# A change to a kernel

A Trainium2 kernel in raw Bass. Each change is traced through the code before it is run; then its result is given, and at the end why.

## The inputs

From the reference program:

~~~python
D_MODEL = 1024
BATCH = 1
SEQ = 512
DEPTH = 2
PLE_DIM = 256
N_EVEN = (DEPTH + 1) // 2
N_ODD = DEPTH // 2
A_WIDTH = D_MODEL // 2
A_GROUPS = 4
A_GROUP_DIM = A_WIDTH // A_GROUPS
A_CHUNK = 128
B_HEADS = 4
B_HEAD_DIM = (D_MODEL // 2) // B_HEADS
B_WIDTH = B_HEADS * B_HEAD_DIM
B_CONV = 4
B_CHUNK = 64
C_HEADS = 8
C_HEAD_DIM = D_MODEL // (2 * C_HEADS)
C_VALUE_DIM = 2 * C_HEAD_DIM
Q_BLOCK = 128
D_FF = 4 * D_MODEL
EVEN_IN = 2 * A_WIDTH + 4 * B_WIDTH + 2 * B_HEADS
NORM_EPS = 1e-6
RES_SCALE = 0.5
N_MIXERS = 2
N_GLA = (DEPTH + 1) // 2
N_NSA = DEPTH // 2
ROPE_THETA = 10000.0
NEG = -1e30
BIG = 1e9
GLA_HEADS = 4
GLA_DK = D_MODEL // 2 // GLA_HEADS
GLA_DV = D_MODEL // GLA_HEADS
GLA_QK = GLA_HEADS * GLA_DK
GLA_V = GLA_HEADS * GLA_DV
GLA_GATE_RANK = 16
GLA_GATE_NORMALIZER = 16.0
GLA_CHUNK = 64
GLA_IN = 2 * GLA_QK + GLA_V + GLA_GATE_RANK + GLA_V
NSA_HEADS = 16
NSA_GROUPS = 4
NSA_HPG = NSA_HEADS // NSA_GROUPS
NSA_DH = D_MODEL // NSA_HEADS
CMP_BLOCK = 32
def setup_inputs(seed=0):
    out = dict(first_inputs(seed))
    for name, value in second_inputs(seed + 1).items():
        if name != "x":
            out[name + "_2"] = value
    return out
def setup_inputs(seed=0):
    import zlib
    import numpy as np
    out = dict(_drawn_inputs(seed))
    spreads = {}
    factors = {'ln_ple': 3.231,
     'gla_b_gk_2': 8.0,
     'nsa_b_gate_2': 8.0,
     'nsa_pe_k_2': 52.506,
     'nsa_pe_v_2': 6.289}
    for name, (base, spread) in spreads.items():
        noise = np.random.default_rng([zlib.crc32(name.encode()), seed]).standard_normal(out[name].shape)
        drawn = base * np.exp(spread * noise) if base else spread * noise
        out[name] = __import__('jax').numpy.asarray(drawn.astype(out[name].dtype))
    for name, factor in factors.items():
        out[name] = (out[name] * factor).astype(out[name].dtype)
    return out
~~~

## The kernel

This version passes the check below. Parts that the changes do not touch are left out, as marked.

~~~python
import math
from contextlib import ExitStack
import numpy as np
import concourse.bass as bass
from concourse import mybir
F32 = mybir.dt.float32
I32 = mybir.dt.int32
U32 = mybir.dt.uint32
FR = mybir.dt.float32r
BF = mybir.dt.bfloat16
ALU = mybir.AluOpType
ACT = mybir.ActivationFunctionType
# ... lines 13 to 16 left out
C_ID, C_ONE, C_U, C_EPS, C_LNQ = 0, 128, 256, 384, 385
# ... lines 18 to 37 left out
        at = G_LM + 64 * (k - 1) if k else G_L0T
# ... lines 39 to 72 left out
        def up(q):
            F(I["w_mlp1"][i], 1024 * q, 1024 * q + 1024)
# ... lines 75 to 124 left out
    def wait_ge(self, *a, **k):
        return self
# ... lines 127 to 132 left out
    def wait_ge(self, sem, n):
        if sem is not None and self.seen.get(sem.name, 0) < n:
            self.seen[sem.name] = n
            self.do.wait_ge(sem, n)
# ... lines 137 to 147 left out
    def up(self, name, *event, by=1):
        self.n[name] = self.n.get(name, 0) + by
        if event:
            self.put(event, name, self.n[name])
        return self.sem(name), by
# ... lines 153 to 155 left out
    def at(self, *event):
        if not self.known:
            return None, 0
        name, n = self.value[event]
        return self.sem(name), n
# ... lines 161 to 169 left out
        self.next, self.fills, self.kept = 0, [0] * 8, set()
# ... lines 171 to 189 left out
    def full(self, *job):
        b, n = self.where.get(job, (0, 1))
        return self.book.sem(f"bank{b}_full"), n
    def read(self, *job):
        return self.book.sem(f"bank{self.where[job][0]}_read"), 1
    def free(self, *job):
        b, n = self.where.get(job, (0, 1))
        return self.book.sem(f"bank{b}_read"), n
EVEN, MLP0, PLE0, ODD, MLP1, PLE1, GLA, NSA = range(8)
TILES = (0, 1, 2, 3), (3, 2, 1, 0)
# ... lines 200 to 204 left out
def turns():
    out = []
    def norm(n):
        out.extend(((("nt", n, t, h), ("xl", n, t, h)) for t in range(4) for h in range(2)))
# ... lines 209 to 212 left out
    def out_norm(i, n):
        for t in TILES[i]:
            squared(i, 0, t)
# ... lines 216 to 222 stand in the diff
    out.extend((("row", w, n), ("full", "row", w, n)) for w in "gb" for n in range(4))
# ... lines 224 to 227 left out
    norm(MLP0)
    mlp(0)
    norm(PLE0)
    norm(ODD)
# ... lines 232 to 259 left out
def bass_decoder_pair(nc, I, K, out):
    with ExitStack() as ctx:
# ... lines 262 to 264 left out
        ps = Banks(book)
        up, at, now = book.up, book.at, book.now
        H = sb("H", [128, 4, 1024])
# ... lines 268 to 273 left out
        with nc.sbuf_tensor("HP", [128, 2, 2, 8, 512], FR) as HP:
            pass
        with nc.sbuf_tensor("PP0", [128, 20480], F32):
            with nc.sbuf_tensor("PP", [128, 2, 2, 512], FR) as PP:
# ... lines 278 to 282 left out
        CB = sb("CB", [128, C_N])
# ... lines 284 to 291 left out
        LNQC = CB[:, C_LNQ:C_LNQ + 1]
        ONEC = CB[:, C_ONE:C_ONE + 1]
# ... lines 294 to 320 left out
        def bank(*job):
            return PS[ps.where[job][0]]
        def tt(x, o, a, b, op):
            return x.do.tensor_tensor(o, a, b, op)
# ... lines 325 to 330 left out
        def act(a, o, i, func, **kw):
            if func in (ACT.Ln, ACT.Exp):
                if a.table != "ln_exp":
                    a.do.preload_act_table_set("natural_log_exp_and_others")
                a.table = "ln_exp"
            elif func not in (ACT.Square, ACT.Copy, ACT.Abs, ACT.Relu):
                a.table = func
            return a.do.activation(o, i, func, **kw)
        def step(x, instruction):
            instruction.then_inc(*up(x.name + "_step"))
            x.wait_ge(*now(x.name + "_step"))
# ... lines 342 to 348 left out
        first_part = {}
# ... lines 350 to 373 left out
        def act_weights(a, upto):
            while a.made <= upto and a.made < len(parts):
                j = a.made
                r, hi, _ = part_views(j)
                a.wait_ge(*at("raw", parts[j][0]))
                if j >= NS_:
                    a.wait_ge(*at("used", j - NS_))
                a.do.copy(hi, r).then_inc(*up("w_hi", "w_hi", j))
                a.made += 1
        def dve_weights(v, upto):
            while v.made <= upto and v.made < len(parts):
                j = v.made
                r, hi, lo = part_views(j)
                v.wait_ge(*at("w_hi", j))
                tt(v, lo, r, hi.bitcast(F32), ALU.subtract).then_inc(*up("w_lo", "w", j))
                u, i, n = parts[j]
                if i == n - 1:
                    book.same(("raw_split", u), ("w", j))
                v.made += 1
# ... lines 393 to 409 left out
        def several(p, job, items, bank=None):
# ... lines 411 to 415 left out
        def turned(p, job, items, bank=None):
# ... lines 417 to 419 left out
                m = p.do.transpose(o, i, IDT[0:i.shape[0], 0:i.shape[0]])
# ... lines 421 to 429 stand in the diff
            bank = ps.take(*job, keep=kept, bank=bank)
# ... lines 431 to 433 left out
            for i, (l, r) in enumerate(pairs):
# ... lines 435 to 440 left out
                if (before + i + 1) % count == 0:
# ... lines 442 to 448 stand in the diff
            p.wait_ge(*ps.empty(*job))
# ... lines 450 to 453 left out
        def feats_first(p, jobs, n, kinds="FFF", mid=()):
            mid = list(mid)
            got = [part(p, kind) for kind in kinds]
            bs = [ps.take(*job) for job in jobs]
# ... lines 458 to 464 stand in the diff
                    m = chain(p, PS[b][0:hi.shape[2], c],
                              three(lambda k: (hi[:, k, :], lo[:, k, :]), lambda k: xs_feat(k, c), 8))
                    if half:
                        m.then_inc(*ps.filled(*job))
                        book.put(("used", j), f"bank{b}_full", ps.where[job][1])
                        first_part[job] = j
# ... lines 471 to 477 stand in the diff
            j = 0
            while j < n_parts:
                n = min(3, n_parts) if (head and j == 0) or (tail and j == n_parts - min(3, n_parts)) else 1
                got = [part(p, kind) for _ in range(n)]
                if j == 0:
                    first_part[tag] = got[0][0]
                for t in tiles:
                    job = (*tag, t)
                    o = bank(*job)
                    c = slice(128 * t, 128 * t + 128)
                    for i, (w, hi, lo) in enumerate(got):
                        kk, N = hi.shape[1], hi.shape[2]
                        done = j + i == n_parts - 1
                        if j + i == 0:
                            p.wait_ge(*ps.empty(*job))
                        p.wait_ge(*at("w", w))
                        ready(p, j + i, t)
                        m = chain(p, o[:, 0:N], three(lambda k: (xs[0][:, kk * (j + i) + k, c], xs[1][:, kk * (j + i) + k, c]),
                                                      lambda k: (hi[:, k, :], lo[:, k, :]), kk), j + i == 0, done)
                        if done:
                            m.then_inc(*ps.filled(*job))
                            ps.drop(*job)
                            if t == tiles[3]:
# ... lines 501 to 506 stand in the diff
                        after(t)
# ... lines 508 to 514 stand in the diff
                return at("x", t)
            if n in (MLP0, MLP1):
                return ps.free("eo" if n == MLP0 else "oo", 1, t)
            if n in (PLE0, PLE1):
                return ps.free("down", n // 4, 3, 1, t)
            if n in (ODD, GLA):
                return at("h_ple", n // 6, 1, t)
# ... lines 522 to 533 left out
        def act_half(a, n, t):
            a.wait_ge(*h_half_at(n, t))
            act(a, XN[:, t % 2, 0:512], H[:, t, 0:512], ACT.Square, accum_out=ss(t)).then_inc(
                *up("half_squared", "half_squared", n, t))
        def dve_half(v, n, t):
            v.wait_ge(*at("half_squared", n, t))
            ts(v, rs(t), ss(t), 1.0 / 1024, EPS, ALU.mult, ALU.add).then_inc(*up("half_mean", "half_mean", n, t))
        def act_scale(a, n, t):
            x = XN[:, t % 2, :]
            a.wait_ge(*h_at(n, t))
            if t >= 2:
                a.wait_ge(*ps.full("nt", n, t - 2, 1))
            if n in HALVED:
                a.wait_ge(*at("half_mean", n, t))
                step(a, act(a, x[:, 512:1024], H[:, t, 512:1024], ACT.Square, accum_out=ss(t)))
                step(a, act(a, rs(t), ss(t), ACT.Ln, scale=1.0 / 1024, bias=rs(t)))
            else:
                step(a, act(a, x, H[:, t, :], ACT.Square, accum_out=ss(t)))
                step(a, act(a, rs(t), ss(t), ACT.Ln, scale=1.0 / 1024, bias=EPSC))
            act(a, rs(t), rs(t), ACT.Exp, scale=-0.5).then_inc(*up("rms", "rms", n, t))
            a.wait_ge(*at("rms", n, t))
            act(a, x[:, 0:512], H[:, t, 0:512], ACT.Copy, scale=rs(t)).then_inc(*up("xn_first", "xn", n, t, 0))
        def dve_scale(v, n, t):
            v.wait_ge(*at("rms", n, t))
            v.wait_ge(*h_at(n, t))
            ts(v, XN[:, t % 2, 512:1024], H[:, t, 512:1024], rs(t), None, ALU.mult).then_inc(
                *up("xn_second", "xn", n, t, 1))
        def pe_turn(p, n, t):
            for h in range(2):
                p.wait_ge(*at("xn", n, t, h))
                turned(p, ("nt", n, t, h), lambda b: [
                    (b[:, 128 * c:128 * c + 128], XN[:, t % 2, 512 * h + 128 * c:512 * h + 128 * c + 128])
                    for c in range(4)])
        def act_turn(a, n, t):
            for h in range(2):
# ... lines 569 to 584 stand in the diff
            x.wait_ge(*at("x_hi", n, t, h))
            hi = XH[:, 4 * h:4 * h + 4, 128 * t:128 * t + 128]
            tt(x, XL[:, 4 * h:4 * h + 4, 128 * t:128 * t + 128], tm("nt", n, t, h).rearrange("p (c n) -> p c n", c=4),
               hi.bitcast(F32), ALU.subtract).then_inc(*up("x_lo_pool" if x.name == "pool" else "x_lo", "xl", n, t, h))
# ... lines 589 to 618 stand in the diff
                p.wait_ge(*at("hid_lo", l, q, 7))
            return ready
        def pe_mlp(p, l):
            n = (MLP0, MLP1)[l]
# ... lines 623 to 629 stand in the diff
                last = q == 3
                toks(p, ("down", l, q, c), hid_ready(l, q), xs=(HP[:, q % 2, 0], HP[:, q % 2, 1]), tail=last and c == 1,
                     after=(lambda t: pe_ready(p, n + 1, t)) if last and c else None)
# ... lines 633 to 643 left out
        def act_mlp(a, l):
# ... lines 645 to 656 left out
            def down(q, c):
                j = first_part["down", l, q, c]
                if q < 3 or c == 0:
                    act_weights(a, j + 6)
                    if q == 3:
                        for t in range(4):
                            act_half(a, n + 1, t)
# ... lines 664 to 671 stand in the diff
                a.do.copy(PP[:, 0, k, :], bank("pt", l, k)[:, :]).then_inc(*up("p_hi", "p_hi", l, k))
# ... lines 673 to 678 left out
        def dve_mlp(v, l):
            n = (MLP0, MLP1)[l]
# ... lines 681 to 689 left out
                        *up("hid_lo", "hid_lo", l, q, m))
# ... lines 691 to 705 stand in the diff
            for k in range(2):
                v.wait_ge(*at("p_hi", l, k))
                hi = PP[:, 0, k, :]
                tt(v, PP[:, 1, k, :], bank("pt", l, k)[:, :], hi.bitcast(F32), ALU.subtract).then_inc(*ps.read("pt", l, k))
# ... lines 710 to 715 left out
        def pool_mlp(g, l):
            g.wait_ge(*at("xl", (MLP0, MLP1)[l], 3, 1))
            load(g, "pn", ("pn", l), PN, I["p"][l, 0].rearrange("(t p) n -> p t n", p=128))
        PV = slot(0, 2).rearrange("p (t n) -> p t n", t=4)
        GTE = slot(8, 2).rearrange("p (t n) -> p t n", t=4)
        def pe_ple(p, l):
# ... lines 722 to 736 stand in the diff
                for t in (1, 3):
# ... lines 738 to 763 stand in the diff
                for t in (0, 2):
                    v.wait_ge(*ps.full("pv", l, c, t))
# ... lines 766 to 791 stand in the diff
        IDC = CS[:, G_ID:G_ID + 64]
# ... lines 793 to 840 left out
        def pe_even(p):
# ... lines 842 to 853 left out
            def after(t):
                if t == 0:
                    pe_row(p, "g", 2)
                elif t == 1:
                    pe_row(p, "g", 3)
                elif t == 3:
                    pe_row(p, "b", 0)
            toks(p, ("ev",), normed(EVEN), after=after, banks=(0, 1, 2, 3),
                 mid=[decay_sums, lambda: pe_row(p, "g", 0), lambda: pe_row(p, "g", 1)])
# ... lines 863 to 957 left out
            def within(n):
                p.wait_ge(*at("qk_decayed", n))
                for h in range(4):
                    m = p.do.matmul(bank("o", n)[:, 128 * h:128 * h + 128], VN[n % 2][:, h, :], QK[:, n, h, :],
                                    start=n == 0 and h == 0, stop=True, skip_group_check=True)
                m.then_inc(*ps.filled("o", n))
# ... lines 964 to 988 left out
            for c in range(2):
                toks(p, ("eo", c), heads_ready, 2, xs=(XH[:, 4:8, :], XL[:, 4:8, :]), tail=True,
                     after=(lambda t: pe_ready(p, MLP0, t)) if c else None)
# ... lines 992 to 1000 left out
        def act_l2(a, j, ms):
            for m in ms:
# ... lines 1003 to 1006 left out
                bias = {"bias": LNQC} if j == 0 else {}
# ... lines 1008 to 1011 left out
        def act_even(a):
# ... lines 1013 to 1015 left out
            pv = bank("few_t", "e")[:, 0:32].rearrange("p (n a h) -> p n a h", n=4, a=2)
# ... lines 1017 to 1061 left out
            def gate(m):
                a.wait_ge(*ps.full("eu", m))
                a.wait_ge(*tm_clear("gu", m))
                act(a, tm("gu", m), bank("eu", m)[:, :], ACT.Gelu_apprx_tanh).then_inc(*ps.read("eu", m))
                act_weights(a, first_part["eu", m] + 3)
# ... lines 1067 to 1110 left out
            for n in range(4):
# ... lines 1112 to 1115 left out
                act(a, Y[u, n, :, l], bank("yu", n)[u, 0:256].rearrange("p (h t) -> p h t", h=4), ACT.Copy,
                    scale=-1.0).then_inc(*ps.read("yu", n))
# ... lines 1118 to 1121 left out
            def head_scale(n):
                x = tm("head", n)
                a.wait_ge(*ps.full("hn", n))
                act(a, x, bank("hn", n)[:, :], ACT.Ln, scale=1.0 / 128, bias=EPSC).then_inc(*ps.read("hn", n))
                a.wait_ge(*ps.free("hn", n))
                act(a, x, x, ACT.Exp, scale=-0.5).then_inc(*up("head_scale", "head_scale", n))
# ... lines 1128 to 1147 left out
            head_half(3)
# ... lines 1149 to 1160 stand in the diff
            v.wait_ge(*tm_clear("row", w, n))
            src, base = (gg, UTR) if w == "g" else (beta, IDT)
            tt(v, quad(tm("row", w, n)), b1(base, 4), b2(v4(src)[:, n, :], 128), ALU.mult).then_inc(*up("row", "row", w, n))
        def dve_gate(v, g):
            v.wait_ge(*ps.full("gate", g))
            v.wait_ge(*at("bs"))
            stt(v, quad(UT[:, g, :]), quad(bank("gate", g)[:, :]), col(R_VG + g), b1(BS[:, 128 * g:128 * g + 128], 4),
                ALU.mult, ALU.add).then_inc(*ps.read("gate", g))
# ... lines 1169 to 1173 left out
        def dve_token_form(v, name, n, dst, sc):
            v.wait_ge(*ps.full(name, n))
            v.wait_ge(*ps.free("gate", 3))
# ... lines 1177 to 1198 left out
        def dve_even(v):
# ... lines 1200 to 1209 left out
            pv = bank("few_t", "e")[:, 0:32].rearrange("p (n a h) -> p n a h", n=4, a=2)
# ... lines 1211 to 1246 left out
            def gate(m):
                v.wait_ge(*ps.free("eu", m))
                v.wait_ge(*ps.free("gate", m))
                tt(v, UT[:, m, :], UT[:, m, :], tm("gu", m), ALU.mult).then_inc(*up("ut", "ut", m))
                dve_weights(v, first_part["eu", m] + 3)
# ... lines 1252 to 1373 left out
            head_rest(3)
# ... lines 1375 to 1390 stand in the diff
            load(g, "ws", ("ws",), WS, I["gmlp_ws"][0].rearrange("g t s -> t g s"))
# ... lines 1392 to 1420 left out
        o_feats = odd_feats()
# ... lines 1422 to 1435 left out
        def pe_odd(p):
# ... lines 1437 to 1452 left out
            def pv(h):
# ... lines 1454 to 1464 left out
            def feats():
                for k in range(8):
                    yield from feat_slowly(p, ("oq", *o_feats[8 + k]), ODD, 6 + k % 2, PER_ROUND, 24 * k)
            rest = feats()
            def round_(i):
                at_unit(scores, i)
                at_unit(turn_, i - 4)
                next(rest, None)
                for f in made_in(i, 2):
                    finish(*f, bank=4)
                for h in head_at(i, 2):
# ... lines 1476 to 1482 stand in the diff
                if k:
                    finish(*o_feats[k - 1])
            finish(*o_feats[7])
            for c in range(2):
                toks(p, ("oc", c), normed(ODD))
            for i in range(NO):
                round_(i)
            toks(p, ("oo", 0), odd_ready, mid=[lambda i=i: round_(i) for i in range(NO, LAST_ROUND + 1)], often=True,
                 banks=(0, 1, 2, 3))
            toks(p, ("oo", 1), odd_ready, tail=True, after=lambda t: pe_ready(p, MLP1, t), banks=(6, 7, 4, 5))
        def act_odd(a):
            def square(j, m):
                a.wait_ge(*ps.full("oq", j, m))
                a.wait_ge(*tm_clear("oq", j, m))
                act(a, tm("oq", j, m), bank("oq", j, m)[:, :], ACT.Square).then_inc(*up("oq_squared", "oq_squared", j, m))
            def finish(j, m):
                x = tm("oq", j, m)
                a.wait_ge(*ps.full("on", j, m))
                act(a, x, bank("on", j, m)[:, :], ACT.Ln, scale=1.0 / 64, bias=EPSC).then_inc(*ps.read("on", j, m))
                a.wait_ge(*ps.free("on", j, m))
                act(a, x, x, ACT.Exp, scale=-0.5).then_inc(*up("oq_scale", "oq_scale", j, m))
# ... lines 1504 to 1516 left out
            def pv(h):
# ... lines 1518 to 1548 left out
            act(a, lam[:, 0:2], lam[:, 0:2], ACT.Exp).then_inc(*up("lam_exp", "lam_exp"))
# ... lines 1550 to 1568 left out
            for t in range(4):
                act_half(a, MLP1, t)
# ... lines 1571 to 1578 stand in the diff
                stt(v, (OQ, OK)[j][:, m, :], bank("oq", j, m)[:, :], qg if j == 0 else col(R_KG), tm("oq", j, m), ALU.mult,
                    ALU.mult).then_inc(*ps.read("oq", j, m))
            def biased(u):
# ... lines 1582 to 1586 left out
                for r in range(2):
                    v.wait_ge(*ps.full("os", u, r))
                    v.do.tensor_tensor_reduce(
                        out=x[:, r, 0:nk], in0=bank("os", u, r)[:, 0:nk], in1=AL[:, h % 2, 512 - nk:512], scale=1.0,
                        scalar=-3.0e38, op0=ALU.add, op1=ALU.max, accum_out=c[:, r:r + 1]).then_inc(*ps.read("os", u, r))
# ... lines 1592 to 1599 left out
            def differ(u):
                nk, c, x = o_width(u), MXC[u % NB], OSB[u % NB]
                v.wait_ge(*at("second", u))
                stt(v, x[:, 0, 0:nk], x[:, 0, 0:nk], c[:, 6:7], x[:, 1, 0:nk], ALU.mult, ALU.add).then_inc(
# ... lines 1604 to 1625 left out
            v.do.tensor_reduce(lam[:, 0:2], DP, AX.X, ALU.add).then_inc(*up("lam_sums", "lam_sums"))
# ... lines 1627 to 1644 left out
            for c in range(2):
# ... lines 1646 to 1660 stand in the diff
            load(g, "c_alibi", ("c_alibi",), CS[:, 0:A_N], K["c_alibi"])
# ... lines 1662 to 1680 left out
        def act_out_square(a, i, c, t):
            a.wait_ge(*ps.full("yo", i, c, t))
# ... lines 1683 to 1685 left out
            act(a, tm("ysq", i, c, t), bank("yo", i, c, t)[:, :], ACT.Square, accum_out=ST[:, 8 + t:9 + t]).then_inc(
# ... lines 1687 to 1692 left out
        def dve_out_gain(v, i, c, t):
            Y, gb = out_slots(i)
            v.wait_ge(*at("ysq", i, c, t))
            v.wait_ge(*at("post_gain", i))
            tt(v, Y[:, t, 512 * c:512 * c + 512], bank("yo", i, c, t)[:, :], gb[:, 512 * c:512 * c + 512],
               ALU.mult).then_inc(*ps.read("yo", i, c, t))
            if not c:
                ts(v, ST[:, 12 + t:13 + t], ST[:, 8 + t:9 + t], 1.0 / 1024, EPS, ALU.mult, ALU.add).then_inc(
                    *up("y_mean", "y_mean", i, t))
        def dve_out_add(v, i, t):
            Y, _ = out_slots(i)
            v.wait_ge(*at("y_scale", i, t))
            v.wait_ge(*ps.free("yo", i, 1, t))
            stt(v, H[:, t, :], Y[:, t, :], ST[:, 12 + t:13 + t], H[:, t, :], ALU.mult, ALU.add).then_inc(
                *up("h_res", "h_res", i, t))
# ... lines 1708 to 1725 left out
        T1 = slot(9)[:, 512:1024]
# ... lines 1727 to 1733 stand in the diff
                several(p, ("gup", h), lambda b: [(b[:, :], UP[:, 128 * h:128 * h + 128], GLR)])
            feat(p, ("gqf", 2), GLA)
            feat(p, ("gqf", 3), GLA)
            for h in range(4):
                feat(p, ("gkf", h), GLA)
            for c in range(2):
                toks(p, ("gv", c), normed(GLA))
# ... lines 1741 to 1778 left out
            for h in range(4):
                if h < 3:
                    feat(p, ("gz", 2 + 2 * h), GLA)
                    feat(p, ("gz", 3 + 2 * h), GLA)
                    values(h + 1)
                outputs(h)
# ... lines 1785 to 1791 stand in the diff
            for h in range(4):
                a.wait_ge(*ps.free("gup", h))
                act(a, GE[h], tm("glr", h), ACT.Abs).then_inc(*up("g_abs", "g_abs", h))
            for h in range(4):
                a.wait_ge(*at("g_abs", h))
                act(a, GE[h], GE[h], ACT.Exp, scale=-1.0).then_inc(*up("g_abs", "g_abs_exp", h))
            for h in range(4):
                a.wait_ge(*at("g_abs_exp", h))
                act(a, GE[h], GE[h], ACT.Ln, bias=ONEC).then_inc(*up("g_soft", "g_soft", h))
            act_weights(a, first_part["gqf", 2] + 3)
            act_weights(a, first_part["gqf", 3] + 3)
            for h in range(4):
                a.wait_ge(*at("scan", h))
                a.wait_ge(*tm_clear("eb", h))
                act(a, tm("eb", h), BB[:, h, :], ACT.Exp).then_inc(*up("g_exp", "eb", h))
            for h in range(4):
                a.wait_ge(*tm_clear("ek", h, 0))
                act(a, tm("ek", h, 0), BB[:, h, :], ACT.Exp, scale=-1.0).then_inc(*up("g_exp", "ek", h, 0))
                a.wait_ge(*at("bk_diff", h))
                act(a, tm("ek", h, 1), tm("ek", h, 1), ACT.Exp).then_inc(*up("g_exp", "ek", h, 1))
                act(a, GL[:, h, :], BB[:, h, 63:512:64], ACT.Exp).then_inc(*up("g_exp", "g_last", h))
# ... lines 1813 to 1837 left out
            def finish_head(h):
# ... lines 1839 to 1842 left out
                act(a, x, x, ACT.Exp, scale=-0.5).then_inc(*up("g_scale", "g_scale", h))
# ... lines 1844 to 1868 left out
# ... lines 1869 to 1878 stand in the diff
            dve_weights(v, first_part["gs",] + 2)
            v.wait_ge(*ps.full("gs"))
            v.do.tensor_copy(GLR, bank("gs")[0:16, :]).then_inc(*ps.read("gs"))
            dve_weights(v, first_part["gs",] + 5)
            for h in range(4):
                v.wait_ge(*ps.full("gup", h))
                v.wait_ge(*tm_clear("glr", h))
                ts(v, tm("glr", h), bank("gup", h)[:, :], gnb[:, h:h + 1], None, ALU.add).then_inc(*ps.read("gup", h))
# ... lines 1887 to 1895 left out
            for h in range(4):
                v.wait_ge(*at("g_log16", h))
                v.wait_ge(*at("c_gla"))
                v.do.tensor_tensor_scan(BB[:, h, :], RS, tm("glr", h), 0.0, ALU.mult, ALU.add).then_inc(*up("scan", "scan", h))
            dve_weights(v, first_part["gqf", 3] + 3)
            for h in range(4):
                v.wait_ge(*ps.full("gqf", h))
# ... lines 1903 to 2000 left out
            for t in range(4):
                dve_out_gain(v, 0, 0, t)
# ... lines 2003 to 2012 stand in the diff
# ... lines 2013 to 2017 left out
            for t in range(4):
                rest_of_x(g, NSA, t, 0)
# ... lines 2020 to 2073 left out
            return ap[:, 0:2 * n].rearrange("p (r m) -> p r m", r=2)
# ... lines 2075 to 2081 stand in the diff
            p.wait_ge(*at("pe_k"))
# ... lines 2083 to 2213 left out
            toks(p, ("yo", 1, 0), mixed_ready, head=True, mid=[lambda: step_(NT - 2), lambda: step_(NT - 1), lambda: step_(NT)],
                 tiles=TILES[1], banks=(0, 1, 2, 3))
            toks(p, ("yo", 1, 1), mixed_ready, tail=True, tiles=TILES[1], banks=(4, 5, 6, 7))
# ... lines 2217 to 2305 left out
        def dve_nsa(v):
# ... lines 2307 to 2413 left out
            def scale(u):
# ... lines 2415 to 2588 left out
        def dve_program(v):
# ... lines 2590 to 2592 left out
            v.wait_ge(*ps.free("column_e"))
# ... lines 2594 to 2607 stand in the diff
            dve_odd(v)
# ... lines 2609 to 2668 left out
~~~

## The check

Each version is built for the chip and then run in the instruction-level simulator with its race detector on. The run must end, and the outputs must be finite and agree with the reference within bounds. A version can fail by a data race, a semaphore race, a deadlock, NaN or inf, wrong values, a read of memory that it has not written, or a refusal by the build. The simulator fills memory that was never written with NaN and refuses most reads of bytes that still belong to an earlier tile.

## Change 1, to the kernel above

~~~diff
--- before.py
+++ after.py
@@ -216,7 +216,7 @@
         for t in TILES[i]:
             squared(i, 1, t)
             if n is not None:
-                for u in ([t - 1] if t else []) + ([3] if t == 3 else []):
+                for u in {2: (0, 1), 3: (2, 3)}.get(t, ()):
                     out.extend((("nt", n, u, h), ("xl", n, u, h)) for h in range(2))
     norm(EVEN)
     out.append((("few", "e"), ("full", "few_t", "e")))
@@ -421,9 +421,12 @@
             m.then_inc(*ps.filled(*job))
         def xs_feat(k, c=slice(0, 512)):
             return XH[:, k, c], XL[:, k, c]
+        def x_whole(p, n, t):
+            for h in (1, 0):
+                p.wait_ge(*at("xl", n, t, h))
         def feat_slowly(p, job, n, bank, count, before=0):
             for t in range(4):
-                p.wait_ge(*at("xl", n, t, 1))
+                x_whole(p, n, t)
             j, hi, lo = part(p, "F")
             first_part[job] = j
             kept = bank is None
@@ -442,7 +445,7 @@
                     yield
         def feat(p, job, n, kind="F", keep=False):
             for t in range(4):
-                p.wait_ge(*at("xl", n, t, 1))
+                x_whole(p, n, t)
             j, hi, lo = part(p, kind)
             b = ps.take(*job, keep=keep)
             p.wait_ge(*at("w", j))
@@ -458,7 +461,7 @@
             for half in range(2):
                 c = slice(256 * half, 256 * half + 256)
                 for t in (2 * half, 2 * half + 1):
-                    p.wait_ge(*at("xl", n, t, 1))
+                    x_whole(p, n, t)
                 for (j, hi, lo), b, job in zip(got, bs, jobs):
                     p.wait_ge(*at("w", j))
                     p.wait_ge(*ps.empty(*job))
@@ -471,7 +474,7 @@
                     elif mid:
                         mid.pop(0)()
         def toks(p, tag, ready, n_parts=4, kind="T", xs=None, tail=False, head=False, mid=(), after=None,
-                 tiles=(0, 1, 2, 3), banks=(None,) * 4, often=False):
+                 within=None, tiles=(0, 1, 2, 3), banks=(None,) * 4, often=False):
             xs, mid = xs or (XH, XL), list(mid)
             for t in range(4):
                 ps.take(*tag, t, keep=True, bank=banks[t])
@@ -501,6 +504,8 @@
                                 book.put(("used", w), f"bank{ps.where[job][0]}_full", ps.where[job][1])
                         elif t == tiles[3]:
                             m.then_inc(*up("w_used", "used", w))
+                        if within and n > 1 and i == 0:
+                            within(t)
                     if mid and (often or n > 1 or t == tiles[3]):
                         mid.pop(0)()
                     if after and j + n == n_parts:
@@ -508,7 +513,7 @@
                 j += n
         def normed(n):
             def ready(p, j, t):
-                p.wait_ge(*at("xl", n, t, 1))
+                x_whole(p, n, t)
             return ready
         def h_at(n, t):
             if n == EVEN:
@@ -569,16 +574,15 @@
                 a.wait_ge(*ps.free("nt", n, t, h))
                 a.do.copy(XH[:, 4 * h:4 * h + 4, 128 * t:128 * t + 128],
                           tm("nt", n, t, h).rearrange("p (c n) -> p c n", c=4)).then_inc(*up("x_hi", "x_hi", n, t, h))
-        def dve_turn(v, n, t):
+        def dve_gain(v, n, t):
             for h in range(2):
                 v.wait_ge(*ps.full("nt", n, t, h))
                 v.wait_ge(*tm_clear("nt", n, t, h))
                 tt(v, tm("nt", n, t, h).rearrange("p (c n) -> p c n", c=4),
                    bank("nt", n, t, h)[:, :].rearrange("p (c n) -> p c n", c=4), b2(col(GAIN[n] + 4 * h, 4), 128),
                    ALU.mult).then_inc(*ps.read("nt", n, t, h))
-            if n == NSA:
-                v.wait_ge(*at("xl", n, t, 0))
-            else:
+        def dve_rest(v, n, t):
+            if n != NSA:
                 rest_of_x(v, n, t, 0)
             rest_of_x(v, n, t, 1)
         def rest_of_x(x, n, t, h):
@@ -589,30 +593,37 @@
         def pe_ready(p, n, t):
             if t:
                 pe_turn(p, n, t - 1)
-            if t == 3:
-                pe_turn(p, n, 3)
-        def act_ready(a, n, t, j=None):
-            if t == 3:
-                act_weights(a, j + 1)
-            act_scale(a, n, t)
-            if t:
-                act_turn(a, n, t - 1)
-            if t == 3:
-                act_weights(a, j + 2)
-                act_turn(a, n, 3)
-                if n != EVEN:
-                    act_weights(a, j + 3)
-        def dve_ready(v, n, t, j=None):
-            if t == 3:
-                dve_weights(v, j + 1)
-            dve_scale(v, n, t)
-            if t:
-                dve_turn(v, n, t - 1)
-            if t == 3:
-                dve_weights(v, j + 2)
-                dve_turn(v, n, 3)
-                if n != EVEN:
-                    dve_weights(v, j + 3)
+        def act_norm(a, n, j):
+            act_scale(a, n, 0)
+            act_scale(a, n, 1)
+            act_turn(a, n, 0)
+            act_scale(a, n, 2)
+            act_turn(a, n, 1)
+            act_weights(a, j + 2)
+            act_scale(a, n, 3)
+            act_weights(a, j + 3)
+            act_turn(a, n, 2)
+            act_turn(a, n, 3)
+        def dve_norm(v, n, j, add):
+            add(0)
+            dve_scale(v, n, 0)
+            add(1)
+            dve_gain(v, n, 0)
+            dve_scale(v, n, 1)
+            dve_rest(v, n, 0)
+            add(2)
+            dve_gain(v, n, 1)
+            dve_scale(v, n, 2)
+            dve_rest(v, n, 1)
+            dve_weights(v, j + 1)
+            add(3)
+            dve_weights(v, j + 2)
+            dve_scale(v, n, 3)
+            dve_gain(v, n, 2)
+            dve_rest(v, n, 2)
+            dve_weights(v, j + 3)
+            dve_gain(v, n, 3)
+            dve_rest(v, n, 3)
         PN = CS[:, 0:1024].rearrange("p (t n) -> p t n", t=4)
         def hid_ready(l, q):
             def ready(p, j, t):
@@ -623,7 +634,7 @@
             def up_(q):
                 first = 3 if q == 0 else 0
                 if first:
-                    feats_first(p, [("up", l, 0, m) for m in range(3)], n)
+                    feats_first(p, [("up", l, 0, m) for m in range(3)], n, mid=[lambda: pe_turn(p, n, 3)])
                 for m in range(first, 8):
                     feat(p, ("up", l, q, m), n)
             def down(q, c):
@@ -664,8 +675,7 @@
                     act_weights(a, j + 6)
                 else:
                     act_weights(a, j + 3)
-                    for t in range(4):
-                        act_ready(a, n + 1, t, j + 3)
+                    act_norm(a, n + 1, j + 3)
             up_(0)
             for k in range(2):
                 a.wait_ge(*ps.full("pt", l, k))
@@ -691,15 +701,17 @@
             def down(q, c):
                 j = first_part["down", l, q, c]
                 dve_weights(v, j + (3 if q == 3 and c else 5))
-                for t in range(4):
+                def add(t):
                     o = H[:, t, 512 * c:512 * c + 512]
                     v.wait_ge(*ps.full("down", l, q, c, t))
                     tt(v, o, o, bank("down", l, q, c, t)[:, :], ALU.add).then_inc(*ps.read("down", l, q, c, t))
+                if q == 3 and c:
+                    dve_norm(v, n + 1, j + 3, add)
+                    return
+                for t in range(4):
+                    add(t)
                     if q == 3:
-                        if c:
-                            dve_ready(v, n + 1, t, j + 3)
-                        else:
-                            dve_half(v, n + 1, t)
+                        dve_half(v, n + 1, t)
                 if q < 3 or c == 0:
                     dve_weights(v, j + 6)
             up_(0)
@@ -722,15 +734,11 @@
             n = (PLE0, PLE1)[l]
             def p_ready(p, j, t):
                 p.wait_ge(*ps.free("pt", l, 1))
-            for c in range(2):
-                toks(p, ("pv", l, c), p_ready, 1, "P", (PP[:, 0], PP[:, 1]))
-            def after(t):
-                if t:
-                    pe_ready(p, n + 1, t - 1)
-                if t == 3:
-                    pe_ready(p, n + 1, 3)
+            toks(p, ("pv", l, 0), p_ready, 1, "P", (PP[:, 0], PP[:, 1]), after=lambda t: pe_turn(p, n, 3) if t == 1 else None)
+            toks(p, ("pv", l, 1), p_ready, 1, "P", (PP[:, 0], PP[:, 1]))
             toks(p, ("pg", l, 0), normed(n), head=True)
-            toks(p, ("pg", l, 1), normed(n), tail=True, after=after)
+            toks(p, ("pg", l, 1), normed(n), tail=True, after=lambda t: pe_turn(p, n + 1, 0) if t == 1 else None,
+                 within=lambda t: pe_turn(p, n + 1, 1) if t == 3 else None)
         def act_ple(a, l):
             n = (PLE0, PLE1)[l]
             for c in range(2):
@@ -738,26 +746,38 @@
                     a.wait_ge(*ps.full("pv", l, c, t))
                     a.do.copy(PV[:, t, 512 * c:512 * c + 512], bank("pv", l, c, t)[:, :]).then_inc(*ps.read("pv", l, c, t))
                 act_weights(a, first_part["pv", l, c] + 3)
-            for c in range(2):
-                j = first_part["pg", l, c]
-                act_weights(a, j + (5 if c == 0 else 3))
-                for t in range(4):
-                    g = GTE[:, t, 512 * c:512 * c + 512]
-                    a.wait_ge(*ps.full("pg", l, c, t))
-                    act(a, g, bank("pg", l, c, t)[:, :], ACT.Exp, scale=-1.0).then_inc(*ps.read("pg", l, c, t))
-                    a.wait_ge(*ps.free("pg", l, c, t))
-                    step(a, act(a, g, g, ACT.Ln, bias=ONEC))
-                    act(a, g, g, ACT.Exp, scale=-1.0).then_inc(*up("ple_gate", "ple_gate", l, c, t))
-                    if t:
-                        if c:
-                            act_ready(a, n + 1, t - 1)
-                        else:
-                            act_half(a, n + 1, t - 1)
-                if c:
-                    act_ready(a, n + 1, 3, j + 3)
-                else:
-                    act_half(a, n + 1, 3)
-                    act_weights(a, j + 6)
+            def gate(c, t):
+                g = GTE[:, t, 512 * c:512 * c + 512]
+                a.wait_ge(*ps.full("pg", l, c, t))
+                act(a, g, bank("pg", l, c, t)[:, :], ACT.Exp, scale=-1.0).then_inc(*ps.read("pg", l, c, t))
+                a.wait_ge(*ps.free("pg", l, c, t))
+                step(a, act(a, g, g, ACT.Ln, bias=ONEC))
+                act(a, g, g, ACT.Exp, scale=-1.0).then_inc(*up("ple_gate", "ple_gate", l, c, t))
+            j = first_part["pg", l, 0]
+            act_weights(a, j + 5)
+            for t in range(4):
+                gate(0, t)
+                if t:
+                    act_half(a, n + 1, t - 1)
+            act_half(a, n + 1, 3)
+            act_weights(a, j + 6)
+            j = first_part["pg", l, 1]
+            act_weights(a, j + 3)
+            gate(1, 0)
+            act_scale(a, n + 1, 0)
+            gate(1, 1)
+            act_turn(a, n + 1, 0)
+            act_scale(a, n + 1, 1)
+            gate(1, 2)
+            act_weights(a, j + 4)
+            act_turn(a, n + 1, 1)
+            act_weights(a, j + 5)
+            gate(1, 3)
+            act_scale(a, n + 1, 2)
+            act_weights(a, j + 6)
+            act_scale(a, n + 1, 3)
+            act_turn(a, n + 1, 2)
+            act_turn(a, n + 1, 3)
         def dve_ple(v, l):
             n = (PLE0, PLE1)[l]
             for c in range(2):
@@ -766,26 +786,42 @@
                     v.do.tensor_copy(PV[:, t, 512 * c:512 * c + 512], bank("pv", l, c, t)[:, :]).then_inc(
                         *ps.read("pv", l, c, t))
                 dve_weights(v, first_part["pv", l, c] + 3)
-            for c in range(2):
-                j = first_part["pg", l, c]
-                dve_weights(v, j + (5 if c == 0 else 3))
-                for t in range(4):
-                    g = GTE[:, t, 512 * c:512 * c + 512]
-                    v.wait_ge(*at("ple_gate", l, c, t))
-                    v.wait_ge(*ps.free("pv", l, c, t))
-                    step(v, tt(v, g, g, PV[:, t, 512 * c:512 * c + 512], ALU.mult))
-                    o = H[:, t, 512 * c:512 * c + 512]
-                    tt(v, o, o, g, ALU.add).then_inc(*up("h_ple", "h_ple", l, c, t))
-                    if t:
-                        if c:
-                            dve_ready(v, n + 1, t - 1)
-                        else:
-                            dve_half(v, n + 1, t - 1)
-                if c:
-                    dve_ready(v, n + 1, 3, j + 3)
-                else:
-                    dve_half(v, n + 1, 3)
-                    dve_weights(v, j + 6)
+            def add(c, t):
+                g = GTE[:, t, 512 * c:512 * c + 512]
+                v.wait_ge(*at("ple_gate", l, c, t))
+                v.wait_ge(*ps.free("pv", l, c, t))
+                step(v, tt(v, g, g, PV[:, t, 512 * c:512 * c + 512], ALU.mult))
+                o = H[:, t, 512 * c:512 * c + 512]
+                tt(v, o, o, g, ALU.add).then_inc(*up("h_ple", "h_ple", l, c, t))
+            j = first_part["pg", l, 0]
+            dve_weights(v, j + 5)
+            for t in range(4):
+                add(0, t)
+                if t:
+                    dve_half(v, n + 1, t - 1)
+            dve_half(v, n + 1, 3)
+            dve_weights(v, j + 6)
+            j = first_part["pg", l, 1]
+            dve_weights(v, j + 3)
+            add(1, 0)
+            dve_scale(v, n + 1, 0)
+            dve_gain(v, n + 1, 0)
+            add(1, 1)
+            dve_scale(v, n + 1, 1)
+            dve_rest(v, n + 1, 0)
+            dve_gain(v, n + 1, 1)
+            dve_weights(v, j + 4)
+            dve_rest(v, n + 1, 1)
+            add(1, 2)
+            add(1, 3)
+            dve_scale(v, n + 1, 2)
+            dve_weights(v, j + 5)
+            dve_gain(v, n + 1, 2)
+            dve_scale(v, n + 1, 3)
+            dve_weights(v, j + 6)
+            dve_rest(v, n + 1, 2)
+            dve_gain(v, n + 1, 3)
+            dve_rest(v, n + 1, 3)
         UST = CS[:, G_US:G_US + 128]
         LM = [None] + [CS[:, G_LM + 64 * k:G_LM + 64 * k + 64] for k in range(5)]
         L0T = CS[:, G_L0T:G_L0T + 64]
@@ -1149,12 +1185,12 @@
             act_weights(a, first_part["eg", 1] + 4)
             for c in range(2):
                 j = first_part["eo", c]
-                for t in range(4):
-                    if c:
-                        act_ready(a, MLP0, t, j + 1)
-                    else:
+                if c:
+                    act_norm(a, MLP0, j + 1)
+                else:
+                    for t in range(4):
                         act_half(a, MLP0, t)
-                act_weights(a, j + 4)
+                    act_weights(a, j + 4)
         def dve_row(v, w, n):
             v.wait_ge(*at("g"))
             v.wait_ge(*at("beta"))
@@ -1375,16 +1411,18 @@
             dve_weights(v, first_part["eg", 1] + 4)
             for c in range(2):
                 j = first_part["eo", c]
-                for t in range(4):
+                def add(t):
                     o = H[:, t, 512 * c:512 * c + 512]
                     v.wait_ge(*ps.full("eo", c, t))
                     v.wait_ge(*ps.free("eg", c, t))
                     tt(v, o, o, bank("eo", c, t)[:, :], ALU.add).then_inc(*ps.read("eo", c, t))
-                    if c:
-                        dve_ready(v, MLP0, t, j + 1)
-                    else:
+                if c:
+                    dve_norm(v, MLP0, j + 1, add)
+                else:
+                    for t in range(4):
+                        add(t)
                         dve_half(v, MLP0, t)
-                dve_weights(v, j + 4)
+                    dve_weights(v, j + 4)
         def pool_even(g):
             g.wait_ge(*at("xl", EVEN, 3, 1))
             load(g, "c_gdn", ("c_gdn",), CS[:, 0:G_N], K["c_gdn"])
@@ -1476,7 +1514,7 @@
                     pv_norm(h)
                 for h in head_at(i, 0):
                     pv(h)
-            feats_first(p, [("oq", *f) for f in o_feats[:3]], ODD)
+            feats_first(p, [("oq", *f) for f in o_feats[:3]], ODD, mid=[lambda: pe_turn(p, ODD, 2), lambda: pe_turn(p, ODD, 3)])
             for k in range(8):
                 if k >= 3:
                     feat(p, ("oq", *o_feats[k]), ODD)
@@ -1571,8 +1609,7 @@
             act_weights(a, j + 6)
             j = first_part["oo", 1]
             act_weights(a, j + 3)
-            for t in range(4):
-                act_ready(a, MLP1, t, j + 3)
+            act_norm(a, MLP1, j + 3)
         def dve_odd(v):
             def finish(j, m):
                 v.wait_ge(*at("oq_scale", j, m))
@@ -1646,15 +1683,16 @@
                 j = first_part["oo", c]
                 if c:
                     dve_weights(v, j + 3)
-                for t in range(4):
+                def add(t):
                     o = H[:, t, 512 * c:512 * c + 512]
                     v.wait_ge(*ps.full("oo", c, t))
                     tt(v, o, o, bank("oo", c, t)[:, :], ALU.add).then_inc(*ps.read("oo", c, t))
-                    if c:
-                        dve_ready(v, MLP1, t, j + 3)
-                    else:
+                if c:
+                    dve_norm(v, MLP1, j + 3, add)
+                else:
+                    for t in range(4):
+                        add(t)
                         dve_half(v, MLP1, t)
-                if not c:
                     dve_weights(v, j + 6)
         def pool_odd(g):
             g.wait_ge(*at("xl", ODD, 3, 1))
@@ -1727,7 +1765,7 @@
         def gla_ready(p, j, t):
             p.wait_ge(*at("gp", 2 * j + 1))
         def pe_gla(p):
-            feats_first(p, [("gs",), ("gqf", 0), ("gqf", 1)], GLA, "SFF")
+            feats_first(p, [("gs",), ("gqf", 0), ("gqf", 1)], GLA, "SFF", [lambda: pe_turn(p, GLA, 2), lambda: pe_turn(p, GLA, 3)])
             for h in range(4):
                 p.wait_ge(*ps.free("gs"))
                 p.wait_ge(*at("gk_up"))
@@ -1785,7 +1823,11 @@
                 if h < 3:
                     finish_head(h)
             toks(p, ("yo", 0, 0), gla_ready, mid=[lambda: finish_head(3)])
-            toks(p, ("yo", 0, 1), gla_ready, tail=True, after=lambda t: pe_ready(p, NSA, t))
+            def within(t):
+                if t == 3:
+                    pe_turn(p, NSA, 0)
+                    pe_turn(p, NSA, 1)
+            toks(p, ("yo", 0, 1), gla_ready, tail=True, within=within)
         def act_gla(a):
             act_weights(a, first_part["gs",] + 3)
             act_weights(a, first_part["gs",] + 5)
@@ -1869,10 +1911,24 @@
             act_weights(a, j + 6)
             j = first_part["yo", 0, 1]
             act_weights(a, j + 3)
-            for t in range(4):
+            def out_scale(t):
                 act_out_square(a, 0, 1, t)
                 act_out_scale(a, 0, t)
-                act_ready(a, NSA, t, j + 3)
+            out_scale(0)
+            out_scale(1)
+            act_scale(a, NSA, 0)
+            act_scale(a, NSA, 1)
+            out_scale(2)
+            act_turn(a, NSA, 0)
+            act_turn(a, NSA, 1)
+            act_weights(a, j + 4)
+            out_scale(3)
+            act_weights(a, j + 5)
+            act_scale(a, NSA, 2)
+            act_weights(a, j + 6)
+            act_scale(a, NSA, 3)
+            act_turn(a, NSA, 2)
+            act_turn(a, NSA, 3)
         def dve_gla(v):
             v.wait_ge(*ps.free("columns"))
             step(v, ts(v, gnb, col(R_BG, 4), 1.0, None, ALU.mult))
@@ -2003,10 +2059,28 @@
             dve_weights(v, j + 6)
             j = first_part["yo", 0, 1]
             dve_weights(v, j + 3)
-            for t in range(4):
-                dve_out_gain(v, 0, 1, t)
-                dve_out_add(v, 0, t)
-                dve_ready(v, NSA, t, j + 3)
+            dve_out_gain(v, 0, 1, 0)
+            dve_out_add(v, 0, 0)
+            dve_out_gain(v, 0, 1, 1)
+            dve_out_add(v, 0, 1)
+            dve_scale(v, NSA, 0)
+            dve_out_gain(v, 0, 1, 2)
+            dve_scale(v, NSA, 1)
+            dve_gain(v, NSA, 0)
+            dve_gain(v, NSA, 1)
+            dve_out_add(v, 0, 2)
+            dve_rest(v, NSA, 0)
+            dve_rest(v, NSA, 1)
+            dve_weights(v, j + 4)
+            dve_out_gain(v, 0, 1, 3)
+            dve_out_add(v, 0, 3)
+            dve_scale(v, NSA, 2)
+            dve_weights(v, j + 6)
+            dve_gain(v, NSA, 2)
+            dve_scale(v, NSA, 3)
+            dve_rest(v, NSA, 2)
+            dve_gain(v, NSA, 3)
+            dve_rest(v, NSA, 3)
         def pool_gla(g):
             g.wait_ge(*at("xl", GLA, 3, 1))
             load(g, "c_gla", ("c_gla",), CS[:, 0:L_N], K["c_gla"])
@@ -2075,7 +2149,7 @@
         def mixed_ready(p, j, t):
             p.wait_ge(*at("mx", t, j // 2))
         def pe_nsa(p):
-            feats_first(p, [("ns",), ("nq", 0), ("nq", 1)], NSA, "SFF")
+            feats_first(p, [("ns",), ("nq", 0), ("nq", 1)], NSA, "SFF", [lambda: pe_turn(p, NSA, 2), lambda: pe_turn(p, NSA, 3)])
             p.wait_ge(*ps.free("ns"))
             turned(p, ("few_t", "n"), lambda b: [
                 (b[:, 48 * t:48 * t + 48], tm("few", "n")[0:48, 128 * t:128 * t + 128]) for t in range(4)])
@@ -2594,14 +2668,18 @@
             dve_scale(v, EVEN, 0)
             dve_scale(v, EVEN, 1)
             dve_weights(v, 0)
-            dve_turn(v, EVEN, 0)
-            dve_turn(v, EVEN, 1)
+            dve_gain(v, EVEN, 0)
+            dve_rest(v, EVEN, 0)
+            dve_gain(v, EVEN, 1)
+            dve_rest(v, EVEN, 1)
             dve_weights(v, 1)
             dve_scale(v, EVEN, 2)
             dve_scale(v, EVEN, 3)
             dve_weights(v, 2)
-            dve_turn(v, EVEN, 2)
-            dve_turn(v, EVEN, 3)
+            dve_gain(v, EVEN, 2)
+            dve_rest(v, EVEN, 2)
+            dve_gain(v, EVEN, 3)
+            dve_rest(v, EVEN, 3)
             dve_even(v)
             dve_mlp(v, 0)
             dve_ple(v, 0)
~~~

### Trace

1. Hunks in order.
 - `out_norm`: the `nt` temporaries follow t=2 (tiles 0, 1) and t=3 (tiles 2, 3).
 - `x_whole` replaces single `xl ... 1` waits in `feat_slowly`, `feat`, `feats_first` and `normed`.
 - `toks` gains `within`, called after the first chain of a multi-part group.
 - `dve_turn` splits into `dve_gain` and `dve_rest`; DVE's wait on NSA's half 0 goes.
 - `pe_ready` loses tile 3. `act_ready`/`dve_ready` become `act_norm`/`dve_norm`.
 - MLP: `pe_turn(p, n, 3)` becomes a `mid` of `feats_first`; the add loops become closures.
 - PLE: PE turns, ACT gates and DVE adds are reordered.
 - Even, odd, GLA, NSA: the same calls regrouped. Start-up: `dve_turn` is spelled out.
 No tile is added; XN, XH, XL, `tm` slots, `nt` banks and weight slots see new timing.

2. `x_whole`. For most norms both halves come from DVE, in order h=0 then h=1, on `x_lo`; the wait on h=1 covers h=0 and `seen` drops the second. For NSA, half 0 is written by Pool under `x_lo_pool` (`rest_of_x(g, NSA, t, 0)`), so DVE's h=1 no longer implies it. Does a PE reader miss Pool's half? All four printed reader helpers now call `x_whole`, which waits on both semaphores. A direct reader in lines 2083-2213 cannot be excluded, but none is printed. Closed by `for h in (1, 0)`.

3. XN has two slots, `t % 2`. `act_scale` for t>=2 waits `ps.full("nt", n, t - 2, 1)` before overwriting, and `dve_scale` waits `rms`, which ACT increments later still. `act_norm` runs scale 0, 1, turn 0, scale 2: tile 2 waits for the turn of tile 0, issued in `after(1)`. Tile 3 waits for the turn of tile 1, in `after(2)`. Neither of those turns waits for later scales. The next norm's `act_half` also writes XN; ACT has by then passed the old norm's turns. Closed.

4. XH overwritten early? In `eo` the stationary operands are XH/XL chunks 4:8, read per tile column. `act_turn(n, 0)` waits `ps.free("nt",...)`, hence DVE's read, hence PE's transpose, which stands after tile 1's chains. The Trainium skill's TensorE page says MATMULs complete in program order, so tile 0's reads are over. In PLE the turn of n+1 tile 1 comes from `within` at t=3: tiles 0 and 1 are complete and tile 3's remaining chains read columns 384:512 only. The late turns of tiles 2 and 3 in `feats_first` write columns 256:512, while half 0 reads 0:256; half 1 first waits `x_whole` for those tiles. Closed.

5. `within` interrupts tile 3's accumulation. Does a transpose clear its bits? The PSUM page confines the clear to the bank written. The tile's bank was taken with `keep=True` and is dropped only at `done`, so `turned` should take other banks. The body of `take` is left out. Two fires? With four parts and `tail`, groups are n=1 then n=3; the `i == 0`, n>1 case occurs once per tile. Closed.

6. Deadlock over `dve_norm`. PE: tiles 0, 1, turn 0, tile 2, turn 1, tile 3, turn 2, then `feats_first` (MLP) or `pv` (PLE) with turn 3.
 - DVE: add 0, scale 0, add 1, gain 0 (turn 0, needs only xn 0), scale 1, rest 0, add 2, gain 1 (turn 1, after tile 2), scale 2, rest 1, weights, add 3.
 - ACT: scale 0, 1, turn 0, scale 2 (add 2 is earlier in DVE), turn 1, weights j+2, scale 3, weights j+3, turns 2 and 3.
 - rest 1 needs x_hi 1, which needs scale 2 before it on ACT; that needs add 2 and turn 0. No cycle.
 - If a `nt` bank formerly held add tile t, that tile's add precedes the matching gain: add 1 before gain 0, add 2 before gain 1, add 3 before gain 2.

7. Weights. `NS_` is left out; values 3 and 4 are tried. For `down`, `act_norm` receives j+3, so its first call reaches j+5, waiting for part j+1 (`NS_`=4) or j+2 (3). Both are used at tile 3, after turn 1, which ACT has already served. The following j+6 needs j+2 or j+3, also tile 3. DVE's j+4 waits for ACT's copy, issued after turn 1 and independent of add 3. In PLE, j+5 on ACT follows `act_turn(a, n + 1, 1)`, so PE has passed `within` and goes on through tile 3. For `eo`, argument j+1 gives j+3, j+4, both reachable by tile 3. Closed for both values.

8. Could PLE's turn 3 take a bank whose reader sits behind gain 3? Assuming cyclic allocation: `down(3,1)` takes b0..b3 (relative), turns 0 and 1 take b4..b7, turn 2 b0, b1, `pv` b2..b5, turn 3 b6, b7. Those last banks held turn 1, read by gain 1. The `pv` banks held adds 2, 3 and turn 0, read earlier than gain 3. Closed under that allocation.

9. `feats_first` with `mid`: three jobs take banks first, then at most four `nt` banks, seven of eight. The first chain needs w for its first part, which DVE makes before gain 2 (ODD: j+4 before rest 1; NSA: before out_gain 3). The second needs j+5: ODD makes it before gain 2; NSA makes j+6 before gain 2. In ODD the second `mid`, turn 3, needs scale 3, which follows gain 2 and needs only turn 2. The third part, j+6, is split before rest 2. In MLP, the third part precedes gain 3. No cycle.

10. PLE gates. ACT: gate 0, scale 0, gate 1, turn 0, scale 1, gate 2, weights, turn 1. DVE: add 0, scale 0, gain 0, add 1, scale 1, rest 0, gain 1. PE turn 0 is in `after(1)`, needing xn 0; gain 0 needs that alone. `gate(1,2)` needs PE's tile 2 only, which precedes turn 1. GTE is read back under `step` and `ple_gate`. Closed.

11. GLA to NSA. `tm` order in `turns()`: squares 0, 1, 2, `nt` tiles 0, 1, square 3, `nt` tiles 2, 3. ACT and DVE follow it: `out_scale(2)` precedes both gains, `out_scale(3)` follows turns 0 and 1. DVE does `dve_gain(v, NSA, 0)` and `dve_gain(v, NSA, 1)` before any rest, so four `nt` temporaries live at once. Are there four slots? The count is left out. The GLA code writes `tm("glr", h)` for h=0..3 and reads all four later in the scan loop on the same DVE queue, so at least four must exist. With four, nt(1,1) reuses square 2, for which `dve_out_gain(v, 0, 1, 2)` waits earlier on DVE; square 3 reuses nt(0,0), released by Pool after `act_turn(a, NSA, 0)`, already issued. PE's turn 1 needs scale 1, behind out_gain 2, which needs tile 2, complete before `within(3)`. Closed.

12. Names. In the printed lines every old caller is replaced; `pe_ready` remains in use. The `add` closures of `eo` and `oo` capture c and run inside the same trip. `pe_even` has its own local `within`, not passed to `toks`.

13. Weighing: no fault follows from the printed lines. The riskiest new access is the four live `nt` temporaries in NSA, closed by the four live `glr` temporaries; next is Pool's half of NSA, closed by `x_whole`. Residual risk lies in the left-out `take`, `NS_` and direct waits on `xl`. Forecast: it passes.

Verdict before the run: it passes the check (chance of passing: 80 in 100).

### Result

The version deadlocked.

~~~text
DeadlockException: Deadlock detected!
simulate(): machine quiescent with 40 timeline(s) still parked — deadlock:
  core 0 I-12145: parked on SemWait { wait: SyncWait { sync_type: semaphore, id: 107, ant_name: Some("bank3_full"), wait_mode: sem_ge_imm, wait_value: Some(35), wait_reg: None }, receive_overhead_ns: 8 }
  core 0 I-15176: parked on SemWait { wait: SyncWait { sync_type: semaphore, id: 147, ant_name: Some("oq_scale"), wait_mode: sem_ge_imm, wait_value: Some(3), wait_reg: None }, receive_overhead_ns: 7 }
[cut]
~~~

## Trying a fix

The message shows one waiter at "bank3_full" 35 and one at "oq_scale" 3; the rest is cut. In `dve_odd`, `finish` waits for the third scale before it reads the third `oq` bank. ACT makes that scale after `ps.full("on", j, m)`, likely the bank 3 wait. The new `mid` of ODD takes four `nt` banks after the three feature banks. Counting takes: features 0 to 2, turns 3 to 6, norms 7 and 8, feature 9, third norm 10, which is the third feature's bank modulo eight. PE therefore needs the read that needs its own matmul. GLA has the same slip: `gup` 2 and 3 meet the banks of `gqf` 0 and 1, read only after all four `gup`. The repair is to keep the late turns and the old bank distances: reserve the turn banks before the feature banks, in ODD, GLA and NSA.

~~~diff
--- before.py
+++ after.py
@@ -455,8 +455,14 @@
             book.put(("used", j), f"bank{b}_full", ps.where[job][1])
             first_part[job] = j
-        def feats_first(p, jobs, n, kinds="FFF", mid=()):
-            mid = list(mid)
+        def feats_first(p, jobs, n, kinds="FFF", mid=(), late=()):
+            mid = [lambda t=t: pe_turn(p, n, t) for t in late] + list(mid)
             got = [part(p, kind) for kind in kinds]
+            first_bank = ps.next
+            if late:
+                ps.next = (first_bank + 2 * len(late)) % 8
             bs = [ps.take(*job) for job in jobs]
+            next_bank = ps.next
+            if late:
+                ps.next = first_bank
             for half in range(2):
                 c = slice(256 * half, 256 * half + 256)
@@ -474,4 +480,6 @@
                     elif mid:
                         mid.pop(0)()
+            if late:
+                ps.next = next_bank
         def toks(p, tag, ready, n_parts=4, kind="T", xs=None, tail=False, head=False, mid=(), after=None,
                  within=None, tiles=(0, 1, 2, 3), banks=(None,) * 4, often=False):
@@ -1515,5 +1523,5 @@
                 for h in head_at(i, 0):
                     pv(h)
-            feats_first(p, [("oq", *f) for f in o_feats[:3]], ODD, mid=[lambda: pe_turn(p, ODD, 2), lambda: pe_turn(p, ODD, 3)])
+            feats_first(p, [("oq", *f) for f in o_feats[:3]], ODD, late=(2, 3))
             for k in range(8):
                 if k >= 3:
@@ -1766,5 +1774,5 @@
             p.wait_ge(*at("gp", 2 * j + 1))
         def pe_gla(p):
-            feats_first(p, [("gs",), ("gqf", 0), ("gqf", 1)], GLA, "SFF", [lambda: pe_turn(p, GLA, 2), lambda: pe_turn(p, GLA, 3)])
+            feats_first(p, [("gs",), ("gqf", 0), ("gqf", 1)], GLA, "SFF", late=(2, 3))
             for h in range(4):
                 p.wait_ge(*ps.free("gs"))
@@ -2150,5 +2158,5 @@
             p.wait_ge(*at("mx", t, j // 2))
         def pe_nsa(p):
-            feats_first(p, [("ns",), ("nq", 0), ("nq", 1)], NSA, "SFF", [lambda: pe_turn(p, NSA, 2), lambda: pe_turn(p, NSA, 3)])
+            feats_first(p, [("ns",), ("nq", 0), ("nq", 1)], NSA, "SFF", late=(2, 3))
             p.wait_ge(*ps.free("ns"))
             turned(p, ("few_t", "n"), lambda b: [
~~~

The turns get four banks, the features the next three, and the third `on` again stands six takes after its feature. The feature banks last held turns 0 and 1, whose gains precede gain 2, so no new cycle appears. GLA and NSA regain their old distances. The risk is the left-out `take`: the patch supposes that `next` is a position modulo eight and that no bank is kept there. A later fault in GLA or NSA may have been hidden. Chance of passing: 72 in 100.

The patched version passed the check.

The run confirms the bank order that the patch restores, though not on a chip. It cures the fault, adds no wait and keeps the turns late; it gives up no part of the change. No run shows the need for the edits of GLA and NSA; for GLA it follows from the printed loops under cyclic allocation, for NSA nothing shown proves it. The ODD waits of ACT and DVE are printed, but the message names no engine, and PE's `finish` and `take` are left out. So the match of the bank 3 waiter to ACT, one bank for each `on` job and the form of `next` were inferred. In the forecast, "six takes after its feature" is false: it is four, from take 6 to take 10.

## Why change 1 failed

The rule comes from the code: a bank's refill waits for its last reader, so a job must not be given a bank whose reader waits for that job, or for a later job of the same queue. Before the change the four `nt` jobs of tiles 2 and 3 took their banks ahead of the three `oq` jobs. That kept each `on` job off the bank of its own `oq`. A chip would hang too, since the hang guide in the Trainium skill lists unsatisfiable semaphore waits as a cause.

The trace in hindsight. Step 9 went wrong. It counted "seven of eight" banks inside `feats_first`, checked weights and turns, and closed with "No cycle". It never carried the rotation on to the jobs that follow, although step 8 had already assumed cyclic allocation.

The order needed was in print: `finish(*o_feats[k - 1])` beside `feat(p, ("oq", *o_feats[k]), ODD)`, with `if k >= 3`, gives on, on, oq, on after the turns.

The trace also missed the clash in GLA. Under the same allocation it follows from two printed loops: DVE waits for each `ps.full("gup", h)` before it reaches `ps.full("gqf", h)`. No run reached it, because ODD comes first; the patched version removes it together with the first.

Step 13 is false with step 9: it says "no fault follows from the printed lines", though the printed order of jobs, with step 8's cyclic allocation, gives this one.

To carry over. When a change reorders takes from a rotating set of buffers, such as PSUM banks, list the buffers past the moved block until every result still held has been read. Look for a job that is given a buffer whose release depends on that job or on one queued behind it.
